# Hymba encoder layer: attention, pooling and FFN over prompt and sample streams

A Trainium2 kernel in Tile, and a series of changes to it. Each change is traced through the code, then its result is given.

The kernel runs one encoder layer over a prompt stream of 512 tokens and a sample stream of 1024. For each it computes modulation columns, the input projection, attention, pooling, the output projection and a squared-ReLU FFN. TensorE multiplies fp32 values, many of them split into F32R high and low parts, into PSUM; ScalarE and VectorE evacuate, normalise and split, GpSimd takes some elementwise work, and DMAs pass `q_d`, `a_d`, `p_d` and `x1_d` through DRAM. Python generators are interleaved by `weave`, which advances background work such as `attention` and `gemv_cols` at a fractional rate per foreground step. Order comes from data dependences and from tile slots: a tile takes a slot of its tag at its first write and keeps it until all its traced accesses are done.

## The inputs

The reference program's inputs, by name, type and shape:

~~~text
x_prompt: float32 [1, 512, 1024]
x_sample: float32 [1, 1024, 1024]
c_prompt: float32 [1, 1024]
c_sample: float32 [1, 1024]
w_ada: float32 [1, 1024, 6144]
b_ada: float32 [1, 6144]
g_pre_mix: float32 [1, 1024]
g_post_mix: float32 [1, 1024]
g_pre_mlp: float32 [1, 1024]
g_post_mlp: float32 [1, 1024]
w_in: float32 [1, 1024, 1280]
g_q: float32 [1, 64]
g_k: float32 [1, 64]
w_pool: float32 [1, 4, 128, 128]
pool_scale: float32 [1, 512]
w_out: float32 [1, 1024, 1024]
w_ff1: float32 [1, 1024, 4096]
w_ff2: float32 [1, 4096, 1024]
~~~

## The kernel

This version passes the check below.

~~~python
from contextlib import ExitStack
import concourse.bass as bass
import concourse.tile as tile
from concourse import mybir
from concourse._compat import with_exitstack
F32 = mybir.dt.float32
F32R = mybir.dt.float32r
I32 = mybir.dt.int32
BF16 = mybir.dt.bfloat16
AF = mybir.ActivationFunctionType
AL = mybir.AluOpType
AX = mybir.AxisListType
PSUM = bass.MemoryType.PSUM
KB = 8
NFB = 32
EPS = 1e-6
PG = ()
MAGIC = float(0x5F3759DF)
V_GPM, V_GQM, V_GPL, V_GQL, V_PS, V_B, V_C = 0, 8, 16, 24, 32, 36, 84
NV = 100
def weave(fg, bgs):
    credit = [0.0] * len(bgs)
    for _ in fg:
        for i, (bg, rate) in enumerate(bgs):
            credit[i] += rate
            while credit[i] >= 1.0:
                credit[i] -= 1.0
                next(bg, None)
def drain(g):
    for _ in g:
        pass
def chain(*gs):
    for g in gs:
        yield from g
@with_exitstack
def hymba_encoder_layer(ctx, tc, xp, xs, ns_, vec, gqk, rope, edge, ident_in, w_ada_c,
                        w_in_k, w_in, w_pool, w_out, w_ff1, w_ff2, yp, ys):
    nc = tc.nc
    T = {0: 512, 1: 1024}
    NH = {0: 1, 1: 2}
    X = {0: xp, 1: xs}
    Y = {0: yp, 1: ys}
    def open_pool(name, bufs=1, **kw):
        g = tc.tile_pool(name=name, bufs=bufs, reuse_waits="tile", **kw)
        p = g.__enter__()
        return p, (lambda: g.__exit__(None, None, None))
    def open_each(prefix, n, **kw):
        ps = [open_pool(f"{prefix}{i}", **kw) for i in range(n)]
        def close():
            for _, c in reversed(ps):
                c()
        return [p for p, _ in ps], close
    const = ctx.enter_context(tc.tile_pool(name="const", bufs=1))
    rpool = ctx.enter_context(tc.tile_pool(name="rpool", bufs=2))
    st_p = ctx.enter_context(tc.tile_pool(name="stats", bufs=2))
    dram = ctx.enter_context(tc.tile_pool(name="dram", bufs=1, space=bass.MemoryType.DRAM))
    ps_mm = ctx.enter_context(tc.tile_pool(name="ps_mm", bufs=2, space=PSUM))
    ps_s = ctx.enter_context(tc.tile_pool(name="ps_s", bufs=1, space=PSUM))
    ps_t = ctx.enter_context(tc.tile_pool(name="ps_t", bufs=2, space=PSUM))
    ps_x = ctx.enter_context(tc.tile_pool(name="ps_x", bufs=1, space=PSUM))
    ps_m = ctx.enter_context(tc.tile_pool(name="ps_m", bufs=1, space=PSUM))
    q_d = {c: dram.tile([4, 64, 2, 2, T[c]], F32, name=f"q_d{c}") for c in (0, 1)}
    a_d = {c: dram.tile([4, 2, 2, 64, T[c]], F32, name=f"a_d{c}") for c in (0, 1)}
    p_d = {c: dram.tile([4, 128, T[c]], F32, name=f"p_d{c}") for c in (0, 1)}
    x1_d = {c: dram.tile([8, 128, T[c]], F32, name=f"x1_d{c}") for c in (0, 1)}
    dma = nc.sync.dma_start
    put = nc.scalar.dma_start
    vt = const.tile([128, NV], F32, name="vt")
    dma(vt, vec)
    ident = const.tile([128, 128], F32, name="ident")
    dma(ident, ident_in)
    ones = const.tile([128, 128], F32, name="ones")
    nc.vector.memset(ones, 1.0)
    mod = const.tile([128, 48, 2], F32, name="mod")
    a_mix = const.tile([128, KB, 2], F32, name="a_mix")
    a_mlp = const.tile([128, KB, 2], F32, name="a_mlp")
    gg_mix = const.tile([128, KB, 2], F32, name="gg_mix")
    gg_mlp = const.tile([128, KB, 2], F32, name="gg_mlp")
    edge_t = const.tile([128, 4, 2, 8], F32, name="edge_t")
    wp = const.tile([128, 4, 128], F32, name="wp")
    def bvec(off, n):
        return vt[:, off:off + n].unsqueeze(2).to_broadcast([128, n, 2])
    sc = const.tile([128, 2, KB], F32, name="sc")
    cvt = vt[:, V_C:V_C + 16].rearrange("p (c k) -> p c k", c=2)
    nc.scalar.activation(out=sc, in_=cvt, func=AF.Exp, scale=-1.0)
    nc.vector.tensor_scalar(sc, sc, 1.0, None, op0=AL.add)
    nc.vector.reciprocal(sc, sc)
    nc.vector.tensor_tensor(sc, sc, cvt, AL.mult)
    def load_raw(src, n=1024):
        r = rpool.tile([128, 1024], F32, tag="raw", name="raw")
        dma(r[:, :n], src)
        return r
    wp_ = [None]
    def load_w(src, n=1024, dst=None):
        r = load_raw(src, n)
        if dst is None:
            fh, fl = (wp_[0].tile([128, 1024], F32R, tag=t, name=t)[:, :n] for t in ("wh", "wl"))
        else:
            fh, fl = dst()
        nc.scalar.activation(out=fh, in_=r[:, :n], func=AF.Copy)
        nc.vector.tensor_tensor(fl, r[:, :n], fh.bitcast(F32), AL.subtract)
        return tuple(f.rearrange("p (k m) -> p k m", m=128) for f in (fh, fl))
    w_seq = []
    w_ready = []
    AHEAD = 2
    def next_w():
        while w_seq and len(w_ready) < AHEAD + 1:
            w_ready.append(load_w(*w_seq.pop(0)))
        return w_ready.pop(0)
    def mm_tile():
        return ps_mm.tile([128, 512], F32, tag="mm", name="mm")
    def block(ps, wh, wl, acts, ks=range(KB)):
        for i, k in enumerate(ks):
            ah, al = acts[k]
            nc.tensor.matmul(ps, lhsT=wh[:, k, :], rhs=ah, start=(i == 0), stop=False)
            nc.tensor.matmul(ps, lhsT=wh[:, k, :], rhs=al, start=False, stop=False)
            nc.tensor.matmul(ps, lhsT=wl[:, k, :], rhs=ah, start=False, stop=(i == len(ks) - 1))
            if i % 2 or i == len(ks) - 1:
                yield
    def rsqrt_small(out, ms, shape, pool, tag):
        t = pool.tile(shape, F32, tag=tag + "t", name="rs_t")
        nc.vector.tensor_scalar(out.bitcast(I32), ms.bitcast(I32), -0.5, MAGIC, op0=AL.mult, op1=AL.add)
        for _ in range(3):
            nc.vector.tensor_tensor(t, out, out, AL.mult)
            nc.vector.scalar_tensor_tensor(t, t, -0.5, ms, op0=AL.mult, op1=AL.mult)
            nc.vector.scalar_tensor_tensor(out, t, 1.5, out, op0=AL.add, op1=AL.mult)
    def norm_bc(ms, n=4):
        rs = st_p.tile([128, n], F32, tag="nv_rs", name="nv_rs")
        rsqrt_small(rs, ms, [128, n], st_p, "nv")
        r = ps_m.tile([128, n * 128], F32, tag="m", name="nv_r")
        for j in range(n):
            nc.tensor.matmul(r[:, j * 128:(j + 1) * 128], lhsT=rs[:, j:j + 1].to_broadcast([128, 128]),
                             rhs=ident, start=True, stop=True)
        rt = st_p.tile([128, n * 128], F32, tag="nv_R", name="nv_R")
        nc.scalar.activation(out=rt, in_=r, func=AF.Copy)
        return rt
    def square_sums(m, sq, first, last):
        n = m.shape[1]
        for j in range(n):
            nc.tensor.matmul(m[:, j, :], lhsT=sq[:, j * 128:(j + 1) * 128], rhs=ones[:, 0:m.shape[2]],
                             start=first and j == 0, stop=last and j == n - 1)
    def sums_tile(n=4):
        return ps_m.tile([128, n, 128], F32, tag="m", name="nv_m")
    def norm_sums(m):
        n = m.shape[1]
        ms = st_p.tile([128, n], F32, tag="nv_ms", name="nv_ms")
        nc.vector.tensor_scalar(ms, m[:, :, 0], 1.0 / 1024.0, EPS, op0=AL.mult, op1=AL.add)
        return norm_bc(ms, n)
    def norm_vec(sqs):
        m = sums_tile(sqs[0].shape[1] // 128)
        for i, sq in enumerate(sqs):
            square_sums(m, sq, i == 0, i == len(sqs) - 1)
        return norm_sums(m)
    def sumsq_add(ss, src, m, eng):
        sq = ss if m == 0 else st_p.tile([128, 512], F32, tag="sq", name="sq")[:, :src.shape[-1]]
        nc.scalar.activation(out=sq, in_=src, func=AF.Square)
        if 0 < m < KB - 1:
            eng.tensor_tensor(ss, ss, sq, AL.add)
        return sq
    def modulate(xt, R, a, sh, hh, hl):
        nc.vector.tensor_tensor(xt, xt, R, AL.mult)
        nc.scalar.activation(out=xt, in_=xt, func=AF.Identity, bias=sh, scale=a)
        nc.scalar.activation(out=hh, in_=xt, func=AF.Copy)
        nc.vector.tensor_tensor(hl, xt, hh.bitcast(F32), AL.subtract)
    def gemv_part(c, jb, r, cb, out):
        nc.vector.tensor_tensor_reduce(out=out, in0=r, in1=cb, op0=AL.mult, op1=AL.add,
                                       scale=1.0, scalar=0.0, accum_out=mod[:, jb, c:c + 1])
    def mod_mix(c, k):
        mc = mod[:, k:k + 9:8, c]
        nc.vector.tensor_tensor(mc, mc, vt[:, V_B + k:V_B + k + 9:8], AL.add)
        nc.vector.scalar_tensor_tensor(a_mix[:, k, c:c + 1], mod[:, 8 + k, c:c + 1], 1.0,
                                       vt[:, V_GPM + k:V_GPM + k + 1], op0=AL.add, op1=AL.mult)
    def gemv_cols(c, cb, lo=16, hi=48, pool=None, on_pool=()):
        for jb in range(lo, hi):
            if pool is None:
                r = load_raw(w_ada_c[jb])
            else:
                r = pool.tile([128, 1024], F32, tag="g", name="g", bufs=1)
                dma(r, w_ada_c[jb])
            if jb % 8 in on_pool:
                nc.gpsimd.tensor_tensor(r, r, cb, AL.mult)
                yield
                with tc.issue_after(last_act[0]):
                    nc.scalar.activation(out=r, in_=r, func=AF.Copy, accum_out=mod[:, jb, c:c + 1])
            else:
                gemv_part(c, jb, r, cb, r)
            if jb % 8 == 7:
                j0 = jb - 7
                mc = mod[:, j0:j0 + 8, c]
                nc.vector.tensor_tensor(mc, mc, vt[:, V_B + j0:V_B + j0 + 8], AL.add)
                if j0 == 16:
                    nc.vector.tensor_tensor(gg_mix[:, :, c], mc, vt[:, V_GQM:V_GQM + 8], AL.mult)
                if j0 == 32:
                    nc.vector.scalar_tensor_tensor(a_mlp[:, :, c], mc, 1.0, vt[:, V_GPL:V_GPL + 8],
                                                   op0=AL.add, op1=AL.mult)
                if j0 == 40:
                    nc.vector.tensor_tensor(gg_mlp[:, :, c], mc, vt[:, V_GQL:V_GQL + 8], AL.mult)
            yield
    def make_cb(c, cb):
        for hf in range(2):
            m = ps_m.tile([128, 512], F32, tag="m", name="cbm")
            for k in range(4):
                kb = hf * 4 + k
                nc.tensor.matmul(m[:, k * 128:(k + 1) * 128],
                                 lhsT=sc[:, c, kb:kb + 1].to_broadcast([128, 128]), rhs=ident,
                                 start=True, stop=True)
            nc.scalar.activation(out=cb[:, hf * 512:(hf + 1) * 512], in_=m, func=AF.Copy)
    attc, attc_close = open_pool("attc", side="right")
    inp, inp_close = open_pool("inp", side="right")
    attp, attp_close = open_pool("attp", side="right")
    pq, pq_close = open_pool("pq", side="right")
    pa, pa_close = open_pool("pa")
    pb, pb_close = open_pool("pb")
    pc, pc_close = open_each("pc", 3)
    pd, pd_close = open_pool("pd")
    ac = {0: attp, 1: attc}
    vst = {c: ac[c].tile([128, T[c] // 128, 2, 2, 64], F32R, name=f"vst{c}") for c in (1, 0)}
    kst = {c: ac[c].tile([128, 2, T[c]], F32, name=f"kst{c}") for c in (1, 0)}
    cb0 = inp.tile([128, 1024], F32, name="cb0")
    tabs = inp.tile([128, 4, 8, 64], F32, name="tabs")
    def tmp(name, tag):
        return inp.tile([128, 512], F32, tag=tag, name=name, bufs=1 if tag == "ub" else 2)
    def setup_rest():
        dma(edge_t, edge)
        dma(wp.rearrange("p g d -> p (g d)"), w_pool)
        gt = tmp("gt", "y")
        dma(gt[:, 0:128], gqk.partition_broadcast(128))
        nc.vector.tensor_scalar(gt[:, 0:64], gt[:, 0:64], 0.125, None, op0=AL.mult)
        cst = tmp("cs", "t2")
        dma(cst, rope)
        cs = cst.rearrange("p (a b d) -> p a b d", a=2, b=8)
        def gb(lo):
            return gt[:, lo:lo + 32].unsqueeze(1).to_broadcast([128, 8, 32])
        for qk in range(2):
            o = 64 * qk
            nc.gpsimd.tensor_tensor(tabs[:, 2 * qk, :, 0:32], cs[:, 0], gb(o), AL.mult)
            nc.gpsimd.tensor_tensor(tabs[:, 2 * qk, :, 32:64], cs[:, 0], gb(o + 32), AL.mult)
            nc.gpsimd.tensor_scalar(tabs[:, 2 * qk + 1, :, 0:32], cs[:, 1], -1.0, None, op0=AL.mult)
            nc.gpsimd.tensor_tensor(tabs[:, 2 * qk + 1, :, 0:32], tabs[:, 2 * qk + 1, :, 0:32], gb(o + 32), AL.mult)
            nc.gpsimd.tensor_tensor(tabs[:, 2 * qk + 1, :, 32:64], cs[:, 1], gb(o), AL.mult)
    R_t = {}
    h_t = {}
    n_post = [0]
    s2 = ps_s.tile([128, 1024], F32, tag="s", name="s2")
    def pre_norm(hf):
        ms = st_p.tile([128, 4], F32, tag="pn_ms", name="pn_ms")
        for j in range(4):
            x = raw_tile()
            dma(x, ns_[hf * 4 + j])
            nc.scalar.activation(out=x, in_=x, func=AF.Square, accum_out=ms[:, j:j + 1])
            yield
        nc.vector.tensor_scalar(ms, ms, 1.0 / 1024.0, EPS, op0=AL.mult, op1=AL.add)
        R_t[1, hf] = norm_bc(ms)
        yield
    def raw_tile():
        return rpool.tile([128, 1024], F32, tag="raw", name="raw")
    def make_h(c, hf, pool):
        R = R_t[c, hf]
        for k in range(KB):
            hh = pool[k].tile([128, 512], F32R, name=f"hh{hf}_{k}")
            hl = pool[k].tile([128, 512], F32R, name=f"hl{hf}_{k}")
            if k % 2 == 0:
                x2 = raw_tile().rearrange("p (k t) -> p k t", k=2)
                dma(x2, X[c][k:k + 2, :, hf * 512:(hf + 1) * 512].rearrange("k p t -> p k t"))
            modulate(x2[:, k % 2], R, a_mix[:, k, c:c + 1], mod[:, k, c:c + 1], hh, hl)
            h_t[c, hf, k] = (hh, hl)
            yield
    last_act = [None]
    def evac(ps, t=None):
        t = st_p.tile([128, 512], F32, tag="ss", name="xT") if t is None else t
        last_act[0] = nc.scalar.activation(out=t, in_=ps, func=AF.Copy).ins
        return t
    def natural(xT, pool=None, tag="t", out=None):
        t = (pool or ps_t).tile([128, 512], F32, tag=tag, name="nat") if out is None else out
        for j in range(4):
            nc.tensor.transpose(t[:, j * 128:(j + 1) * 128], xT[:, j * 128:(j + 1) * 128], ident)
        return t
    def qk_post(c, hf, xT, blk):
        is_q = blk < 4
        n_post[0] += 1
        t = natural(xT, ps_m, "m") if n_post[0] % 2 else natural(xT, out=s2[:, 512:1024])
        yield
        sq = st_p.tile([128, 512], F32, tag="sq", name="sqh")
        nc.scalar.activation(out=sq, in_=t, func=AF.Square)
        ms = st_p.tile([128, 8], F32, tag="qms", name="qms")
        nc.vector.tensor_reduce(ms, sq.rearrange("p (g d) -> p g d", d=64), AX.X, AL.add)
        nc.vector.tensor_scalar(ms, ms, 1.0 / 64.0, EPS, op0=AL.mult, op1=AL.add)
        rs = st_p.tile([128, 8], F32, tag="qrs", name="qrs")
        rsqrt_small(rs, ms, [128, 8], st_p, "q")
        yield
        y = tmp("y", "y")
        nc.vector.tensor_tensor(y.rearrange("p (g d) -> p g d", d=64), t.rearrange("p (g d) -> p g d", d=64),
                                rs.unsqueeze(2).to_broadcast([128, 8, 64]), AL.mult)
        b0 = hf * 4
        tC = tabs[:, 0 if is_q else 2, b0:b0 + 4, :].unsqueeze(2).to_broadcast([128, 4, 2, 64])
        tS = tabs[:, 1 if is_q else 3, b0:b0 + 4, :].unsqueeze(2).to_broadcast([128, 4, 2, 64])
        t2 = tmp("t2", "t2")
        y4, b4 = (z.rearrange("p (j h d) -> p j h d", j=4, h=2) for z in (y, t2))
        nc.vector.tensor_tensor(b4[:, :, :, 0:32], y4[:, :, :, 32:64], tS[:, :, :, 0:32], AL.mult)
        nc.vector.tensor_tensor(b4[:, :, :, 32:64], y4[:, :, :, 0:32], tS[:, :, :, 32:64], AL.mult)
        nc.vector.tensor_tensor(y4, y4, tC, AL.mult)
        nc.vector.tensor_tensor(y, y, t2, AL.add)
        yield
        tt = natural(y)
        hl = inp.tile([128, 2, 512], F32R, tag="rh", name="rh", bufs=2)
        nc.scalar.activation(out=hl[:, 0], in_=tt, func=AF.Copy)
        nc.vector.tensor_tensor(hl[:, 1], tt, hl[:, 0].bitcast(F32), AL.subtract)
        sl = slice(hf * 512, (hf + 1) * 512)
        if is_q:
            for h in range(2):
                put(q_d[c][blk, :, h, :, sl], hl[h * 64:h * 64 + 64].bitcast(F32))
        else:
            for p in range(2):
                for h in range(2):
                    put(kst[c][p * 64:p * 64 + 64, h, sl], hl[h * 64:h * 64 + 64, p].bitcast(F32))
        yield
    def v_post(c, hf, xT):
        t = natural(xT)
        tv = t.rearrange("p (j h d) -> p j h d", j=4, h=2)
        vh = vst[c][:, hf * 4:hf * 4 + 4, :, 0, :]
        vl = vst[c][:, hf * 4:hf * 4 + 4, :, 1, :]
        nc.scalar.activation(out=vh, in_=tv, func=AF.Copy)
        nc.vector.tensor_tensor(vl, tv, vh.bitcast(F32), AL.subtract)
        yield
    u_t = {}
    def u_evac(c, hf, ps, g):
        n = T[c]
        if hf == 0:
            u = pq.tile([128, 8 + 512 + 8], F32, name=f"up{g}") if c == 0 else \
                inp.tile([128, 8 + 1024 + 8], F32, tag="u", name="u", bufs=1)
            nc.gpsimd.memset(u[:, 0:8], 0.0)
            nc.gpsimd.memset(u[:, 8 + n:16 + n], 0.0)
            u_t[c, g] = u
        nc.scalar.activation(out=u_t[c, g][:, 8 + hf * 512:8 + (hf + 1) * 512], in_=ps, func=AF.Copy)
    def u_post(c, g):
        u = u_t[c, g]
        w = 2 << g
        hw = w // 2
        for f in range(NH[c]):
            t0 = f * 512
            cur, off, width, step = u, 8 + t0 - hw, 512 + w - 1, 1
            for lv in range(g + 1):
                width -= step
                nx = inp.tile([128, 528], F32, tag=f"pl{lv % 2}", name="pl", bufs=1)
                (nc.gpsimd if c and lv == 0 else nc.vector).tensor_tensor(nx[:, :width], cur[:, off:off + width],
                                                              cur[:, off + step:off + step + width], AL.add)
                cur, off = nx, 0
                step *= 2
                yield
            mx = tmp("mx", "ub")
            uc = u[:, 8 + t0:8 + t0 + 512]
            nc.vector.scalar_tensor_tensor(mx, cur[:, :512], 1.0 / w, uc, op0=AL.mult, op1=AL.subtract)
            if f == 0:
                nc.vector.tensor_tensor(mx[:, 0:hw], cur[:, 0:hw], edge_t[:, g, 0, 0:hw], AL.mult)
                nc.vector.tensor_tensor(mx[:, 0:hw], mx[:, 0:hw], uc[:, 0:hw], AL.subtract)
            if f == NH[c] - 1 and hw > 1:
                e0 = 512 - (hw - 1)
                nc.vector.tensor_tensor(mx[:, e0:512], cur[:, e0:512], edge_t[:, g, 1, 0:hw - 1], AL.mult)
                nc.vector.tensor_tensor(mx[:, e0:512], mx[:, e0:512], uc[:, e0:512], AL.subtract)
            for _ in range(1 + 2 * c):
                yield
            pp = ps_m.tile([128, 512], F32, tag="m", name="pp")
            nc.tensor.matmul(pp, lhsT=wp[:, g, :], rhs=mx, start=True, stop=True)
            po = st_p.tile([128, 512], F32, tag="sq", name="po")
            nc.scalar.activation(out=po, in_=pp, func=AF.Copy, scale=vt[:, V_PS + g:V_PS + g + 1])
            put(p_d[c][g, :, t0:t0 + 512], po)
            yield
    STRIPES = (4, 5, 0, 1, 2, 3, 6, 7, 8, 9)
    def in_proj_p():
        pss = [mm_tile() for _ in range(2)]
        pss += [ps_t.tile([128, 512], F32, tag="t", name="tb") for _ in range(2)]
        pss += [s2[:, 0:512], s2[:, 512:1024], ps_x.tile([128, 512], F32, tag="x", name="xb")]
        hp = []
        ss = st_p.tile([128, 512], F32, tag="ss", name="ss")
        for k in range(KB):
            t = pd.tile([128, 512], F32, name=f"hp{k}")
            dma(t, xp[k])
            hp.append(t)
        for k in range(KB):
            if k == 0:
                nc.scalar.activation(out=ss, in_=hp[k], func=AF.Square)
            else:
                sq = st_p.tile([128, 512], F32, tag="sq", name="sq")
                nc.scalar.activation(out=sq, in_=hp[k], func=AF.Square)
                nc.vector.tensor_tensor(ss, ss, sq, AL.add)
        R = norm_vec([ss])
        make_cb(0, cb0)
        make_cb(1, cb1)
        for k in range(KB):
            g = []
            for jb in (k, 8 + k):
                r = pa.tile([128, 1024], F32, tag="ga", name="ga", bufs=5)
                dma(r, w_ada_c[jb])
                junk = inp.tile([128, 1024], BF16, tag="u", name="junk", bufs=1)
                gemv_part(0, jb, r, cb0, junk)
                g.append((jb, r))
            w = pb.tile([128, 7, 128], F32, name=f"pw{k}")
            dma(w.rearrange("p b m -> p (b m)"), w_in_k[k])
            mod_mix(0, k)
            nc.vector.tensor_tensor(hp[k], hp[k], R, AL.mult)
            nc.scalar.activation(out=hp[k], in_=hp[k], func=AF.Identity, bias=mod[:, k, 0:1], scale=a_mix[:, k, 0:1])
            for i in range(7):
                nc.tensor.matmul(pss[i], lhsT=w[:, i, :], rhs=hp[k], start=(k == 0), stop=(k == KB - 1))
                yield
            for jb, r in g:
                gemv_part(1, jb, r, cb1, r)
            mod_mix(1, k)
        xs_ = {}
        for i in (2, 3, 0, 4, 5, 1):
            xs_[STRIPES[i]] = evac(pss[i], pq.tile([128, 512], F32, name=f"xp{i}"))
        u_evac(0, 0, pss[6], 0)
        yield
        posts.append(qk_post(0, 0, xs_[4], 4))
        posts.append(qk_post(0, 0, xs_[0], 0))
        posts.append(v_post(0, 0, xs_[5]))
        posts.append(u_post(0, 0))
        rp = run_posts()
        for g in range(1, 4):
            w = pc[g - 1].tile([128, 8, 128], F32, name=f"pu{g}")
            dma(w, w_in[6 + g].rearrange("p k m -> p (k m)"))
            ps = mm_tile()
            for k in range(KB):
                nc.tensor.matmul(ps, lhsT=w[:, k, :], rhs=hp[k], start=(k == 0), stop=(k == KB - 1))
                if k % 2:
                    next(rp, None)
                yield
            u_evac(0, 0, ps, g)
            posts.append(u_post(0, g))
        for b in (1, 2, 3):
            posts.append(qk_post(0, 0, xs_[b], b))
        for _ in rp:
            yield
    S_IN = (4, 5, 9, 0, 8, 1, 7, 2, 6, 3)
    def in_proj_s():
        pend = []
        ws = {}
        for blk, hf in [(b, f) for f in range(2) for b in S_IN[:3]] + [(b, f) for b in S_IN[3:] for f in range(2)]:
            if hf == 0:
                ws[blk] = next_w()
            wh, wl = ws[blk]
            ps = mm_tile()
            for _ in block(ps, wh, wl, [h_t[1, hf, k] for k in range(KB)]):
                if pend and next(pend[0], 1) == 1:
                    pend.pop(0)
                yield
            if blk < 5:
                pend.append(qk_post(1, hf, evac(ps), blk))
            elif blk == 5:
                pend.append(v_post(1, hf, evac(ps)))
            else:
                u_evac(1, hf, ps, blk - 6)
                if hf == 1:
                    pend.append(u_post(1, blk - 6))
        while pend:
            drain(pend.pop(0))
            yield
    def attention(c, pool):
        n = T[c]
        nkb = n // 128
        ns = n // 512
        units = [(qb, j) for j in range(4) for qb in range(nkb)]
        state = {}
        def qk(u, h):
            qb, j = units[u]
            kv = j // 2
            if h == 0:
                qc = 1
                if qb % qc == 0:
                    q2 = pool.tile([128, 2, 2, qc * 128], F32, tag="q", name="q", bufs=2)
                    for dup in range(2):
                        dma(q2[dup * 64:dup * 64 + 64],
                                            q_d[c][j, :, :, :, qb * 128:(qb + qc) * 128])
                    state["q"] = q2
                q = state["q"][:, :, :, qb % qc * 128:qb % qc * 128 + 128].bitcast(F32R)
                ph = pool.tile([128, nkb, 2, 128], F32R, tag="ph", name="ph", bufs=2)
                pl = pool.tile([128, nkb, 2, 128], F32R, tag="pl", name="pl", bufs=2)
                state[u] = {"q": q, "ph": ph, "pl": pl}
            q = state[u]["q"]
            s = ps_s.tile([128, 1024], F32, tag="s", name="s") if c else s2
            for f in range(ns):
                for p in range(2):
                    nc.tensor.matmul(s[:, f * 512:(f + 1) * 512], lhsT=q[:, h, p, :],
                                     rhs=kst[c][:, kv, f * 512:(f + 1) * 512].bitcast(F32R),
                                     start=(p == 0), stop=(p == 1))
            mx = st_p.tile([128, 1], F32, tag="amx", name="amx", bufs=3)
            den = st_p.tile([128, 1], F32, tag="aden", name="aden", bufs=3)
            nc.vector.tensor_reduce(mx, s[:, :n], AX.X, AL.max, negate=True)
            pr = pool.tile([128, n], F32, tag="p", name="p", bufs=3)
            nc.scalar.activation(out=pr, in_=s[:, :n], func=AF.Exp, bias=mx, accum_out=den)
            nc.vector.reciprocal(den, den)
            nc.vector.tensor_scalar(pr, pr, den, None, op0=AL.mult)
            state[u][h] = pr
        def tr(u, h, f):
            pr = state[u][h]
            t = ps_t.tile([128, 4, 128], F32, tag="t", name="pT")
            for k in range(4):
                nc.tensor.transpose(t[:, k, :], pr[:, (4 * f + k) * 128:(4 * f + k + 1) * 128], ident)
            hi = state[u]["ph"][:, 4 * f:4 * f + 4, h, :]
            lo = state[u]["pl"][:, 4 * f:4 * f + 4, h, :]
            nc.scalar.activation(out=hi, in_=t, func=AF.Copy)
            nc.vector.tensor_tensor(lo, t, hi.bitcast(F32), AL.subtract)
        def pv(u):
            qb, j = units[u]
            kv = j // 2
            st = state.pop(u)
            x = ps_x.tile([128, 2, 128], F32, tag="x", name="x")
            for k in range(nkb):
                v = vst[c][:, k, kv].rearrange("p a d -> p (a d)")
                nc.tensor.matmul(x, lhsT=v, rhs=st["ph"][:, k], start=(k == 0), stop=False)
                nc.tensor.matmul(x, lhsT=v, rhs=st["pl"][:, k], start=False, stop=(k == nkb - 1))
                if k % 4 == 3:
                    yield
            ao = pool.tile([128, 2, 128], F32, tag="ao", name="ao", bufs=2)
            nc.scalar.activation(out=ao, in_=x, func=AF.Copy)
            put(a_d[c][j].rearrange("h p d t -> (p d) h t")[:, :, qb * 128:(qb + 1) * 128], ao)
        nu = len(units)
        for i in range(2 * nu + 3):
            if i < 2 * nu:
                qk(i // 2, i % 2)
                yield
            if 1 <= i <= 2 * nu:
                for f in range(ns):
                    tr((i - 1) // 2, (i - 1) % 2, f)
                    yield
            if i >= 3 and i % 2 == 1:
                yield from pv((i - 3) // 2)
    ss_t = {}
    acc = {}
    hb = {}
    ring = [[], 0]
    land_ = [None, 0]
    def land():
        return land_[0].tile([128, 512], F32, tag="x", name="x", bufs=land_[1])
    def pair():
        pools, n = ring
        ring[1] += 1
        n %= sum(b for _, b in pools)
        for i, (pool, b) in enumerate(pools):
            if n < b:
                return tuple(pool.tile([128, 512], F32R, tag=f"f{t}{i}", name=f"f{t}", bufs=b) for t in "hl")
            n -= b
    def hi_lo(c, hf):
        return [(t[:, 0], t[:, 1]) for t in hb[c, hf]]
    def out_proj(c, hf):
        sl = slice(hf * 512, (hf + 1) * 512)
        acts = {}
        for k in (4, 5, 6, 7, 0, 1, 2, 3):
            if k < 4:
                if k < 2:
                    r, r2 = acc[c, hf][2 * k:2 * k + 2]
                else:
                    t = raw_tile()
                    r, r2 = t[:, 0:512], t[:, 512:1024]
                for p, z in enumerate((r, r2)):
                    for h in range(2):
                        dma(z[h * 64:h * 64 + 64], a_d[c][k, h, p, :, sl])
                nc.gpsimd.tensor_tensor(r, r, r2, AL.add)
            else:
                r = acc[c, hf][k]
                dma(r, p_d[c][k - 4, :, sl])
            hh, hl = pair()
            nc.scalar.activation(out=hh, in_=r, func=AF.Copy)
            nc.vector.tensor_tensor(hl, r, hh.bitcast(F32), AL.subtract)
            acts[k] = (hh, hl)
        yield
        ss = st_p.tile([128, 512], F32, tag="ss", name="ss")
        for m in range(KB):
            wh, wl = next_w()
            ps = mm_tile()
            yield from block(ps, wh, wl, acts, ks=(4, 5, 6, 7, 0, 1, 2, 3))
            nc.scalar.activation(out=acc[c, hf][m], in_=ps, func=AF.Copy)
            sq = sumsq_add(ss, acc[c, hf][m], m, nc.gpsimd)
        ss_t[c, hf] = ss, sq
    def out_post(c, hf):
        sl = slice(hf * 512, (hf + 1) * 512)
        R = norm_vec(ss_t[c, hf])
        yield
        sqs = []
        if c == 0:
            sums = sums_tile()
        else:
            ss = st_p.tile([128, 512], F32, tag="ss", name="ss2")
        for m in range(KB):
            mx = acc[c, hf][m]
            xt = land()
            dma(xt, X[c][m, :, sl])
            nc.vector.scalar_tensor_tensor(mx, mx, gg_mix[:, m, c:c + 1], R, op0=AL.mult, op1=AL.mult)
            (nc.gpsimd if m % 2 and c == 0 else nc.vector).tensor_tensor(mx, mx, xt, AL.add)
            put(x1_d[c][m, :, sl], mx)
            if c == 0:
                nc.scalar.activation(out=xt, in_=mx, func=AF.Square)
                sqs.append(xt)
                if m > 1:
                    square_sums(sums, sqs[m - 2], m == 2, False)
            else:
                sq = sumsq_add(ss, mx, m, nc.gpsimd)
            yield
        if c == 0:
            for m in (KB - 2, KB - 1):
                square_sums(sums, sqs[m], False, m == KB - 1)
            R2 = norm_sums(sums)
        else:
            R2 = norm_vec([ss, sq])
        yield
        for m, (hh, hl) in enumerate(hi_lo(c, hf)):
            modulate(acc[c, hf][m], R2, a_mlp[:, m, c:c + 1], mod[:, 24 + m, c:c + 1], hh, hl)
            yield
    def ffn_ops(c, groups, split):
        allh = [(hf, 0, 512) for hf in range(NH[c])]
        ops = []
        g0 = done = 0
        def ff1(fb, hfs):
            ops.append(((w_ff1[fb],), fb, None, hfs))
        for gi, G in enumerate(groups):
            first, last = gi == 0, gi == len(groups) - 1
            if first and split:
                for h in allh:
                    for fb in range(G):
                        ff1(fb, [h])
                done = G
            while done < min(g0 + G + 1, NFB):
                ff1(done, allh)
                done += 1
            if last and split:
                for h in allh[:-1] + [(NH[c] - 1, 0, 256), (NH[c] - 1, 256, 256)]:
                    for m in range(KB):
                        w = None
                        if h[0] == 0:
                            w = (w_ff2[m, :, g0:g0 + G, :], G * 128) + \
                                ((lambda m=m: tuple(hb[c, 0][m][:, i, :G * 128] for i in range(2)),) if m > 2 else ())
                        ops.append((w, None, (m, g0, G, first, last), [h]))
            else:
                for m in range(KB):
                    ops.append(((w_ff2[m, :, g0:g0 + G, :], G * 128), None, (m, g0, G, first, last), allh))
            g0 += G
        return ops
    def ffn(c, pool, ops, fin, last_group):
        f_t = {}
        kept = {}
        for w, fb, cols, hfs in ops:
            if w is None:
                wh, wl = kept[cols[0]]
            else:
                wh, wl = next_w()
            for hf, t0, n in hfs:
                ps = mm_tile()[:, :n]
                if fb is not None:
                    yield from block(ps, wh, wl, hi_lo(c, hf))
                    r = land() if c == 0 else pool.tile([128, 512], F32, tag="r", name="r", bufs=2)
                    fh, fl = pair()
                    last_act[0] = nc.scalar.activation(out=r, in_=ps, func=AF.Relu).ins
                    nc.scalar.activation(out=fh, in_=r, func=AF.Square)
                    nc.gpsimd.tensor_tensor(r, r, r, AL.mult)
                    nc.vector.tensor_tensor(fl, r, fh.bitcast(F32), AL.subtract)
                    f_t[fb, hf] = (fh, fl)
                    continue
                m, g0, G, first, last = cols
                if last and (m, hf) == (0, 0):
                    last_group()
                sl = slice(t0, t0 + n)
                a = acc[c, hf][m][:, sl]
                yield from block(ps, wh, wl, [tuple(f[:, sl] for f in f_t[g0 + i, hf]) for i in range(G)], range(G))
                if first:
                    nc.scalar.activation(out=a, in_=ps, func=AF.Copy)
                else:
                    nc.vector.tensor_tensor(a, a, ps, AL.add)
                if last:
                    kept[m] = wh, wl
                    if m == 0 and t0 == 0:
                        ss_t[c, hf] = st_p.tile([128, 512], F32, tag="ss", name="ssf")
                    ss = ss_t[c, hf][:, sl]
                    sq = sumsq_add(ss, a, m, nc.vector)
                    if m == KB - 1:
                        fin((c, hf, [ss, sq], t0, n))
    def finish(c, hf, sqs, t0=0, n=512, lands=4):
        sl = slice(hf * 512 + t0, hf * 512 + t0 + n)
        g = 512 // n
        steps = range(0, KB, g)
        xts = {}
        def load(m):
            xts[m] = land()
            dma(xts[m].rearrange("p (m t) -> p m t", m=g), x1_d[c][m:m + g, :, sl].rearrange("m p t -> p m t"))
        for m in steps[:lands]:
            load(m)
        R = norm_vec(sqs)
        yield
        for m in steps:
            if m not in xts:
                load(m)
            for i in range(g):
                a = acc[c, hf][m + i][:, t0:t0 + n]
                xt = xts[m][:, i * n:i * n + n]
                out = a if g == 1 else xt
                gg = gg_mlp[:, m + i, c:c + 1]
                if (m + i) % (2 if g == 1 else 3) == 1:
                    nc.scalar.activation(out=a, in_=a, func=AF.Copy, scale=gg)
                    nc.gpsimd.tensor_tensor(a, a, R, AL.mult)
                    nc.gpsimd.tensor_tensor(out, a, xt, AL.add)
                else:
                    nc.vector.scalar_tensor_tensor(a, a, gg, R, op0=AL.mult, op1=AL.mult)
                    nc.vector.tensor_tensor(out, a, xt, AL.add)
                yield
                yield
            dma(Y[c][m:m + g, :, sl].rearrange("m p t -> p m t"),
                (a if g == 1 else xts[m]).rearrange("p (m t) -> p m t", m=g))
    posts = []
    def run_posts():
        while posts:
            for _ in posts.pop(0):
                yield
    cb1 = pa.tile([128, 1024], F32, name="cb1")
    ip = in_proj_p()
    for _ in range(20):
        next(ip)
    setup_rest()
    weave(ip, [(chain(pre_norm(0), pre_norm(1)), 0.32)])
    for z in (pd_close, pc_close, pb_close, pa_close):
        z()
    pq_close()
    wpool = ctx.enter_context(tc.tile_pool(name="wpool", bufs=3, reuse_waits="tile"))
    wp_[0] = wpool
    hs0, hs0_close = open_each("hs0", KB)
    hs1, hs1_close = open_each("hs1", KB)
    drain(make_h(1, 0, hs0))
    w_seq += [(w_in[b],) for b in S_IN]
    w_seq += [(w_out[m],) for m in range(KB)]
    p_ops = ffn_ops(0, [7, 7, 6, 6, 6], False)
    w_seq += [op[0] for op in p_ops]
    w_seq += [(w_out[m],) for _ in range(2) for m in range(KB)]
    s_ops = ffn_ops(1, [5, 5, 5, 5, 4, 4, 4], True)
    w_seq += [op[0] for op in s_ops if op[0]]
    for _ in range(3):
        w_ready.append(load_w(*w_seq.pop(0)))
    drain(make_h(1, 1, hs1))
    att0, att0_close = open_pool("att0", side="right")
    bg = attention(0, att0)
    gv = gemv_cols(0, cb0, 16, 40, inp, PG)
    weave(in_proj_s(), [(bg, 1.35), (gv, 0.2)])
    drain(bg)
    drain(gv)
    att0_close()
    attp_close()
    inp_close()
    hs1_close()
    hs0_close()
    def hb_tiles(pools, name):
        return [p.tile([128, 2, 512], F32R, name=f"{name}{i}") for i, p in enumerate(pools)]
    def acc_tiles(pools, name):
        return [p.tile([128, 512], F32, name=f"{name}{i}") for i, p in enumerate(pools)]
    ea, ea_close = open_each("ea", KB)
    eb, eb_close = open_each("eb", KB)
    hb[0, 0] = hb[1, 1] = hb_tiles(ea, "hA")
    acc[0, 0] = acc[1, 1] = acc_tiles(eb, "accA")
    f0, f0_close = open_pool("f0")
    ring[:] = [(f0, 8)], 0
    land_[:] = f0, 4
    att1, att1_close = open_pool("att1", side="right")
    bg = attention(1, att1)
    cb = f0.tile([128, 1024], F32, name="cb")
    weave(out_proj(0, 0), [(bg, 0.5)])
    def gemv_rest():
        make_cb(0, cb)
        yield from gemv_cols(0, cb, 40)
        make_cb(1, cb)
        yield from gemv_cols(1, cb)
    gv = gemv_rest()
    fin = []
    weave(out_post(0, 0), [(bg, 1.5)])
    weave(ffn(0, f0, p_ops, fin.append, lambda: None), [(bg, 1.0), (gv, 0.2)])
    drain(bg)
    drain(gv)
    att1_close()
    attc_close()
    f0_close()
    fa, fa_close = open_pool("fa", side="right")
    ed, ed_close = open_each("ed", KB, side="right")
    fb, fb_close = open_pool("fb", side="right")
    ec, ec_close = open_each("ec", KB)
    f1, f1_close = open_pool("f1")
    hb[1, 0] = hb_tiles(ec, "hB")
    acc[1, 0] = acc_tiles(ed, "accB")
    ring[:] = [(fa, 8), (fb, 4)], 0
    land_[:] = f1, 4
    weave(out_proj(1, 0), [(finish(*fin.pop()), 0.7)])
    weave(out_proj(1, 1), [(out_post(1, 0), 0.7)])
    op = out_post(1, 1)
    fin = []
    right = [fb_close]
    def last_group():
        right.pop()()
        fx, fx_close = open_pool("fx", side="right")
        right.append(fx_close)
        land_[:] = fx, 8
    def finished(a):
        fin.append(finish(*a, lands=8))
    for _ in chain(ffn(1, f1, s_ops, finished, last_group), [0]):
        next(op, None)
        if fin and next(fin[0], 1) == 1:
            fin.pop(0)
    drain(op)
    for f in fin:
        drain(f)
    for z in (f1_close, ec_close, right[0], ed_close, fa_close, eb_close, ea_close):
        z()
_ORDER = ["xp", "xs", "ns_", "vec", "gqk", "rope", "edge", "ident", "w_ada_c", "w_in_k", "w_in", "w_pool",
          "w_out", "w_ff1", "w_ff2"]
def _layout(i):
    import numpy as np
    def a(name):
        return np.asarray(i[name])
    def cols(v):
        return v.reshape(-1, 128).T
    def xt(v):
        return v[0].T.reshape(8, 128, -1)
    def stat(w):
        k, m = w.shape
        return w.reshape(k // 128, 128, m // 128, 128).transpose(2, 1, 0, 3)
    w_ada = a("w_ada")[0]
    w_in = a("w_in")[0]
    rows = (np.arange(1024) // 64).astype(np.float32)
    colp = (np.arange(1024) % 64).astype(np.float32)
    inv = (np.float32(1.0) / (np.float32(10000.0) ** (np.arange(16, dtype=np.float32) / np.float32(16)))).astype(np.float32)
    ang = np.concatenate([rows[:, None] * inv, colp[:, None] * inv], axis=1).astype(np.float32)
    rope = np.stack([np.cos(ang), np.sin(ang)]).astype(np.float32).reshape(2, 8, 128, 32).transpose(2, 0, 1, 3)
    edge = np.ones((128, 4, 2, 8), np.float32)
    for g in range(4):
        hw = 1 << g
        for t in range(hw):
            edge[:, g, 0, t] = np.float32(1.0) / np.float32(t + hw)
        for t in range(hw - 1):
            edge[:, g, 1, t] = np.float32(1.0) / np.float32(2 * hw - 1 - t)
    out = {
        "xp": xt(a("x_prompt")), "xs": xt(a("x_sample")),
        "ns_": a("x_sample")[0].reshape(8, 128, 1024),
        "vec": np.concatenate([cols(a(n)[0]) for n in ("g_pre_mix", "g_post_mix", "g_pre_mlp", "g_post_mlp",
                                                       "pool_scale", "b_ada", )]
                              + [cols(a("c_prompt")[0]), cols(a("c_sample")[0])], axis=1),
        "gqk": np.concatenate([a("g_q")[0], a("g_k")[0]]).reshape(1, 128)[0],
        "rope": rope.reshape(128, 512), "edge": edge, "ident": np.eye(128, dtype=np.float32),
        "w_ada_c": w_ada.T.reshape(48, 128, 1024),
        "w_in_k": w_in[:, np.concatenate([np.arange(128) + 128 * b for b in (4, 5, 0, 1, 2, 3, 6)])]
        .reshape(8, 128, 896),
        "w_in": stat(w_in), "w_pool": a("w_pool")[0].transpose(1, 0, 2).reshape(128, 512),
        "w_out": stat(a("w_out")[0]), "w_ff1": stat(a("w_ff1")[0]), "w_ff2": stat(a("w_ff2")[0]),
    }
    return {k: np.ascontiguousarray(v) for k, v in out.items()}
def kernel(**inputs):
    import numpy as np
    import concourse.bacc as bacc
    from concourse.bass_utils import run_bass_kernel_spmd
    arrs = _layout(inputs)
    nc = bacc.Bacc("TRN2", target_bir_lowering=False, num_devices=1)
    feed, args = {}, []
    for n in _ORDER:
        feed[f"in_{n}"] = arrs[n]
        args.append(nc.dram_tensor(f"in_{n}", arrs[n].shape, mybir.dt.from_np(arrs[n].dtype), kind="ExternalInput").ap())
    for n, t in (("yp", 512), ("ys", 1024)):
        args.append(nc.dram_tensor(f"out_{n}", (8, 128, t), F32, kind="ExternalOutput").ap())
    with tile.TileContext(nc) as tc:
        hymba_encoder_layer(tc, *args)
    r = run_bass_kernel_spmd(nc, [feed], core_ids=[0])
    res = r.results[0]
    return tuple(np.ascontiguousarray(res[f"out_{n}"].reshape(1024, t).T[None])
                 for n, t in (("yp", 512), ("ys", 1024)))
~~~

## The check

Each version is built for the chip and then run in the instruction-level simulator with its race detector on. The run must end, and the outputs must be finite and agree with the reference within bounds. A version can fail by a data race (a PSUM bank conflict among them), a semaphore race, a deadlock, NaN or inf, wrong values, a read of memory that it has not written, or a refusal by the build. The simulator fills memory that was never written with NaN and refuses most reads of bytes that still belong to an earlier tile. Tile gives a tile its slot at its first write; tiles of one tag take their slots in the order in which the code first writes them, while other ready work may be reordered; a deadlock over slots is found when the kernel is built.

## Change 1, to the kernel above

~~~diff
--- before.py
+++ after.py
@@ -14,7 +14,6 @@
 KB = 8
 NFB = 32
 EPS = 1e-6
-PG = ()
 MAGIC = float(0x5F3759DF)
 V_GPM, V_GQM, V_GPL, V_GQL, V_PS, V_B, V_C = 0, 8, 16, 24, 32, 36, 84
 NV = 100
@@ -163,27 +162,23 @@
         nc.scalar.activation(out=hh, in_=xt, func=AF.Copy)
         nc.vector.tensor_tensor(hl, xt, hh.bitcast(F32), AL.subtract)
     def gemv_part(c, jb, r, cb, out):
-        nc.vector.tensor_tensor_reduce(out=out, in0=r, in1=cb, op0=AL.mult, op1=AL.add,
-                                       scale=1.0, scalar=0.0, accum_out=mod[:, jb, c:c + 1])
+        return nc.vector.tensor_tensor_reduce(out=out, in0=r, in1=cb, op0=AL.mult, op1=AL.add,
+                                              scale=1.0, scalar=0.0, accum_out=mod[:, jb, c:c + 1])
     def mod_mix(c, k):
         mc = mod[:, k:k + 9:8, c]
         nc.vector.tensor_tensor(mc, mc, vt[:, V_B + k:V_B + k + 9:8], AL.add)
         nc.vector.scalar_tensor_tensor(a_mix[:, k, c:c + 1], mod[:, 8 + k, c:c + 1], 1.0,
                                        vt[:, V_GPM + k:V_GPM + k + 1], op0=AL.add, op1=AL.mult)
-    def gemv_cols(c, cb, lo=16, hi=48, pool=None, on_pool=()):
+    def gemv_cols(c, cb, lo=16, hi=48, pool=None):
         for jb in range(lo, hi):
             if pool is None:
                 r = load_raw(w_ada_c[jb])
             else:
                 r = pool.tile([128, 1024], F32, tag="g", name="g", bufs=1)
                 dma(r, w_ada_c[jb])
-            if jb % 8 in on_pool:
-                nc.gpsimd.tensor_tensor(r, r, cb, AL.mult)
-                yield
-                with tc.issue_after(last_act[0]):
-                    nc.scalar.activation(out=r, in_=r, func=AF.Copy, accum_out=mod[:, jb, c:c + 1])
-            else:
-                gemv_part(c, jb, r, cb, r)
+            ins = gemv_part(c, jb, r, cb, r)
+            if pool is not None:
+                tc.keep_in_program_order(ins)
             if jb % 8 == 7:
                 j0 = jb - 7
                 mc = mod[:, j0:j0 + 8, c]
@@ -265,10 +260,9 @@
             modulate(x2[:, k % 2], R, a_mix[:, k, c:c + 1], mod[:, k, c:c + 1], hh, hl)
             h_t[c, hf, k] = (hh, hl)
             yield
-    last_act = [None]
     def evac(ps, t=None):
         t = st_p.tile([128, 512], F32, tag="ss", name="xT") if t is None else t
-        last_act[0] = nc.scalar.activation(out=t, in_=ps, func=AF.Copy).ins
+        nc.scalar.activation(out=t, in_=ps, func=AF.Copy)
         return t
     def natural(xT, pool=None, tag="t", out=None):
         t = (pool or ps_t).tile([128, 512], F32, tag=tag, name="nat") if out is None else out
@@ -359,7 +353,7 @@
                 nc.vector.tensor_tensor(mx[:, e0:512], mx[:, e0:512], uc[:, e0:512], AL.subtract)
             for _ in range(1 + 2 * c):
                 yield
-            pp = ps_m.tile([128, 512], F32, tag="m", name="pp")
+            pp = ps_t.tile([128, 512], F32, tag="t", name="pp")
             nc.tensor.matmul(pp, lhsT=wp[:, g, :], rhs=mx, start=True, stop=True)
             po = st_p.tile([128, 512], F32, tag="sq", name="po")
             nc.scalar.activation(out=po, in_=pp, func=AF.Copy, scale=vt[:, V_PS + g:V_PS + g + 1])
@@ -416,7 +410,7 @@
         posts.append(u_post(0, 0))
         rp = run_posts()
         for g in range(1, 4):
-            w = pc[g - 1].tile([128, 8, 128], F32, name=f"pu{g}")
+            w = pc[3 - g].tile([128, 8, 128], F32, name=f"pu{g}")
             dma(w, w_in[6 + g].rearrange("p k m -> p (k m)"))
             ps = mm_tile()
             for k in range(KB):
@@ -432,7 +426,7 @@
             yield
     S_IN = (4, 5, 9, 0, 8, 1, 7, 2, 6, 3)
     def in_proj_s():
-        pend = []
+        pend, pend_u = [], []
         ws = {}
         for blk, hf in [(b, f) for f in range(2) for b in S_IN[:3]] + [(b, f) for b in S_IN[3:] for f in range(2)]:
             if hf == 0:
@@ -440,19 +434,24 @@
             wh, wl = ws[blk]
             ps = mm_tile()
             for _ in block(ps, wh, wl, [h_t[1, hf, k] for k in range(KB)]):
-                if pend and next(pend[0], 1) == 1:
-                    pend.pop(0)
+                for q in (pend, pend_u, pend_u):
+                    if q and next(q[0], 1) == 1:
+                        q.pop(0)
                 yield
             if blk < 5:
                 pend.append(qk_post(1, hf, evac(ps), blk))
             elif blk == 5:
                 pend.append(v_post(1, hf, evac(ps)))
             else:
+                while pend_u and hf == 0:
+                    drain(pend_u.pop(0))
                 u_evac(1, hf, ps, blk - 6)
                 if hf == 1:
-                    pend.append(u_post(1, blk - 6))
-        while pend:
-            drain(pend.pop(0))
+                    pend_u.append(u_post(1, blk - 6))
+        while pend or pend_u:
+            for q in (pend, pend_u):
+                if q and next(q[0], 1) == 1:
+                    q.pop(0)
             yield
     def attention(c, pool):
         n = T[c]
@@ -488,7 +487,10 @@
             pr = pool.tile([128, n], F32, tag="p", name="p", bufs=3)
             nc.scalar.activation(out=pr, in_=s[:, :n], func=AF.Exp, bias=mx, accum_out=den)
             nc.vector.reciprocal(den, den)
-            nc.vector.tensor_scalar(pr, pr, den, None, op0=AL.mult)
+            if h == 0:
+                nc.scalar.activation(out=pr, in_=pr, func=AF.Copy, scale=den)
+            else:
+                nc.vector.tensor_scalar(pr, pr, den, None, op0=AL.mult)
             state[u][h] = pr
         def tr(u, h, f):
             pr = state[u][h]
@@ -648,7 +650,7 @@
                     yield from block(ps, wh, wl, hi_lo(c, hf))
                     r = land() if c == 0 else pool.tile([128, 512], F32, tag="r", name="r", bufs=2)
                     fh, fl = pair()
-                    last_act[0] = nc.scalar.activation(out=r, in_=ps, func=AF.Relu).ins
+                    nc.scalar.activation(out=r, in_=ps, func=AF.Relu)
                     nc.scalar.activation(out=fh, in_=r, func=AF.Square)
                     nc.gpsimd.tensor_tensor(r, r, r, AL.mult)
                     nc.vector.tensor_tensor(fl, r, fh.bitcast(F32), AL.subtract)
@@ -734,8 +736,10 @@
     drain(make_h(1, 1, hs1))
     att0, att0_close = open_pool("att0", side="right")
     bg = attention(0, att0)
-    gv = gemv_cols(0, cb0, 16, 40, inp, PG)
-    weave(in_proj_s(), [(bg, 1.35), (gv, 0.2)])
+    gv = gemv_cols(0, cb0, 16, 40, inp)
+    gv = chain([0] * 6, gv)
+    bg = chain([0] * 6, bg)
+    weave(in_proj_s(), [(bg, 1.2), (gv, 0.3)])
     drain(bg)
     drain(gv)
     att0_close()
~~~

The change advances `u_post` through its own list `pend_u`, moves `pp` to `ps_t`, pins `gemv_part`, reverses the `pc` pools and retimes the weave. Two things are to be checked: whether every read of the single `u` buffer is traced before `u_evac` first writes the next one, and whether each `pp` finds a slot of tag `t` whose last reader is traced before it.

`u_post(1, g)` is queued only after the half-1 `u_evac`, and it holds every read of that `u`. Before the next half-0 `u_evac` stands `while pend_u and hf == 0:` with `drain(pend_u.pop(0))`, which exhausts the list. All reads of the old `u` are therefore traced before the memset that takes the single slot.

Tag `t` of `ps_t` has two slots. The two `tb` tiles are evacuated before any post runs. `natural(y)`, the `natural(xT)` of `v_post`, `pT` and `pp` are each written and read between two yields, `pp` by the activation into `po`. Whichever list advances next, the holder's last reader is already traced. `po` and `sqh` share `sq` in the same one-step manner.

The pinned `gemv_part` first appears at call 7 of `gv`; at rate 0.3 that is yield 24, the end of the sixth block. The two weights loaded ahead wait for blocks `(4, 1)` and `(5, 1)`, traced fourth and fifth, so VectorE work before the pin waits on nothing behind it; each later load waits for blocks already traced.

Verdict: it passes the check.

Result: the version passed the check.

## Change 2, on top of change 1

This one passes the check and is taken as given; a later change starts from it.

~~~diff
--- before.py
+++ after.py
@@ -410,7 +410,7 @@
         posts.append(u_post(0, 0))
         rp = run_posts()
         for g in range(1, 4):
-            w = pc[3 - g].tile([128, 8, 128], F32, name=f"pu{g}")
+            w = pc[g - 1].tile([128, 8, 128], F32, name=f"pu{g}")
             dma(w, w_in[6 + g].rearrange("p k m -> p (k m)"))
             ps = mm_tile()
             for k in range(KB):
~~~

## Change 3, to the kernel above

~~~diff
--- before.py
+++ after.py
@@ -15,6 +15,7 @@
 NFB = 32
 EPS = 1e-6
 PG = ()
+LIN = True
 MAGIC = float(0x5F3759DF)
 V_GPM, V_GQM, V_GPL, V_GQL, V_PS, V_B, V_C = 0, 8, 16, 24, 32, 36, 84
 NV = 100
@@ -63,6 +64,18 @@
     a_d = {c: dram.tile([4, 2, 2, 64, T[c]], F32, name=f"a_d{c}") for c in (0, 1)}
     p_d = {c: dram.tile([4, 128, T[c]], F32, name=f"p_d{c}") for c in (0, 1)}
     x1_d = {c: dram.tile([8, 128, T[c]], F32, name=f"x1_d{c}") for c in (0, 1)}
+    pe_last = [None]
+    class PE:
+        def __getattr__(self, n):
+            f = getattr(nc.tensor, n)
+            def g(*a, **k):
+                r = f(*a, **k)
+                if pe_last[0] is not None and LIN:
+                    tc.add_manual_dep(r.ins, pe_last[0], mybir.DependencyInfo(mybir.DependencyClass.NoSync, mybir.DependencyReason.DATA), reason="order")
+                pe_last[0] = r.ins.name
+                return r
+            return g
+    tensor = PE()
     dma = nc.sync.dma_start
     put = nc.scalar.dma_start
     vt = const.tile([128, NV], F32, name="vt")
@@ -112,9 +125,9 @@
     def block(ps, wh, wl, acts, ks=range(KB)):
         for i, k in enumerate(ks):
             ah, al = acts[k]
-            nc.tensor.matmul(ps, lhsT=wh[:, k, :], rhs=ah, start=(i == 0), stop=False)
-            nc.tensor.matmul(ps, lhsT=wh[:, k, :], rhs=al, start=False, stop=False)
-            nc.tensor.matmul(ps, lhsT=wl[:, k, :], rhs=ah, start=False, stop=(i == len(ks) - 1))
+            tensor.matmul(ps, lhsT=wh[:, k, :], rhs=ah, start=(i == 0), stop=False)
+            tensor.matmul(ps, lhsT=wh[:, k, :], rhs=al, start=False, stop=False)
+            tensor.matmul(ps, lhsT=wl[:, k, :], rhs=ah, start=False, stop=(i == len(ks) - 1))
             if i % 2 or i == len(ks) - 1:
                 yield
     def rsqrt_small(out, ms, shape, pool, tag):
@@ -129,7 +142,7 @@
         rsqrt_small(rs, ms, [128, n], st_p, "nv")
         r = ps_m.tile([128, n * 128], F32, tag="m", name="nv_r")
         for j in range(n):
-            nc.tensor.matmul(r[:, j * 128:(j + 1) * 128], lhsT=rs[:, j:j + 1].to_broadcast([128, 128]),
+            tensor.matmul(r[:, j * 128:(j + 1) * 128], lhsT=rs[:, j:j + 1].to_broadcast([128, 128]),
                              rhs=ident, start=True, stop=True)
         rt = st_p.tile([128, n * 128], F32, tag="nv_R", name="nv_R")
         nc.scalar.activation(out=rt, in_=r, func=AF.Copy)
@@ -137,7 +150,7 @@
     def square_sums(m, sq, first, last):
         n = m.shape[1]
         for j in range(n):
-            nc.tensor.matmul(m[:, j, :], lhsT=sq[:, j * 128:(j + 1) * 128], rhs=ones[:, 0:m.shape[2]],
+            tensor.matmul(m[:, j, :], lhsT=sq[:, j * 128:(j + 1) * 128], rhs=ones[:, 0:m.shape[2]],
                              start=first and j == 0, stop=last and j == n - 1)
     def sums_tile(n=4):
         return ps_m.tile([128, n, 128], F32, tag="m", name="nv_m")
@@ -201,7 +214,7 @@
             m = ps_m.tile([128, 512], F32, tag="m", name="cbm")
             for k in range(4):
                 kb = hf * 4 + k
-                nc.tensor.matmul(m[:, k * 128:(k + 1) * 128],
+                tensor.matmul(m[:, k * 128:(k + 1) * 128],
                                  lhsT=sc[:, c, kb:kb + 1].to_broadcast([128, 128]), rhs=ident,
                                  start=True, stop=True)
             nc.scalar.activation(out=cb[:, hf * 512:(hf + 1) * 512], in_=m, func=AF.Copy)
@@ -273,7 +286,7 @@
     def natural(xT, pool=None, tag="t", out=None):
         t = (pool or ps_t).tile([128, 512], F32, tag=tag, name="nat") if out is None else out
         for j in range(4):
-            nc.tensor.transpose(t[:, j * 128:(j + 1) * 128], xT[:, j * 128:(j + 1) * 128], ident)
+            tensor.transpose(t[:, j * 128:(j + 1) * 128], xT[:, j * 128:(j + 1) * 128], ident)
         return t
     def qk_post(c, hf, xT, blk):
         is_q = blk < 4
@@ -360,7 +373,7 @@
             for _ in range(1 + 2 * c):
                 yield
             pp = ps_m.tile([128, 512], F32, tag="m", name="pp")
-            nc.tensor.matmul(pp, lhsT=wp[:, g, :], rhs=mx, start=True, stop=True)
+            tensor.matmul(pp, lhsT=wp[:, g, :], rhs=mx, start=True, stop=True)
             po = st_p.tile([128, 512], F32, tag="sq", name="po")
             nc.scalar.activation(out=po, in_=pp, func=AF.Copy, scale=vt[:, V_PS + g:V_PS + g + 1])
             put(p_d[c][g, :, t0:t0 + 512], po)
@@ -400,7 +413,7 @@
             nc.vector.tensor_tensor(hp[k], hp[k], R, AL.mult)
             nc.scalar.activation(out=hp[k], in_=hp[k], func=AF.Identity, bias=mod[:, k, 0:1], scale=a_mix[:, k, 0:1])
             for i in range(7):
-                nc.tensor.matmul(pss[i], lhsT=w[:, i, :], rhs=hp[k], start=(k == 0), stop=(k == KB - 1))
+                tensor.matmul(pss[i], lhsT=w[:, i, :], rhs=hp[k], start=(k == 0), stop=(k == KB - 1))
                 yield
             for jb, r in g:
                 gemv_part(1, jb, r, cb1, r)
@@ -420,7 +433,7 @@
             dma(w, w_in[6 + g].rearrange("p k m -> p (k m)"))
             ps = mm_tile()
             for k in range(KB):
-                nc.tensor.matmul(ps, lhsT=w[:, k, :], rhs=hp[k], start=(k == 0), stop=(k == KB - 1))
+                tensor.matmul(ps, lhsT=w[:, k, :], rhs=hp[k], start=(k == 0), stop=(k == KB - 1))
                 if k % 2:
                     next(rp, None)
                 yield
@@ -479,7 +492,7 @@
             s = ps_s.tile([128, 1024], F32, tag="s", name="s") if c else s2
             for f in range(ns):
                 for p in range(2):
-                    nc.tensor.matmul(s[:, f * 512:(f + 1) * 512], lhsT=q[:, h, p, :],
+                    tensor.matmul(s[:, f * 512:(f + 1) * 512], lhsT=q[:, h, p, :],
                                      rhs=kst[c][:, kv, f * 512:(f + 1) * 512].bitcast(F32R),
                                      start=(p == 0), stop=(p == 1))
             mx = st_p.tile([128, 1], F32, tag="amx", name="amx", bufs=3)
@@ -648,7 +661,7 @@
                     yield from block(ps, wh, wl, hi_lo(c, hf))
                     r = land() if c == 0 else pool.tile([128, 512], F32, tag="r", name="r", bufs=2)
                     fh, fl = pair()
-                    last_act[0] = nc.scalar.activation(out=r, in_=ps, func=AF.Relu).ins
+                    nc.scalar.activation(out=r, in_=ps, func=AF.Relu)
                     nc.scalar.activation(out=fh, in_=r, func=AF.Square)
                     nc.gpsimd.tensor_tensor(r, r, r, AL.mult)
                     nc.vector.tensor_tensor(fl, r, fh.bitcast(F32), AL.subtract)
@@ -734,8 +747,10 @@
     drain(make_h(1, 1, hs1))
     att0, att0_close = open_pool("att0", side="right")
     bg = attention(0, att0)
-    gv = gemv_cols(0, cb0, 16, 40, inp, PG)
-    weave(in_proj_s(), [(bg, 1.35), (gv, 0.2)])
+    gv = gemv_cols(0, cb0, 16, 40, inp)
+    gv = chain([0] * 6, gv)
+    bg = chain([0] * 6, bg)
+    weave(in_proj_s(), [(bg, 1.2), (gv, 0.3)])
     drain(bg)
     drain(gv)
     att0_close()
~~~

The change routes most TensorE calls through a wrapper that links each to the one before it with `tc.add_manual_dep`, and retimes the `in_proj_s` weave. Two things are to be checked: whether the edge from `r.ins` to `pe_last[0]` places the newer instruction after the older, and whether that chain, with `tr` and `pv` outside it, agrees with the order in which PSUM slots are released.

`issue_after` queues the work of its block on the anchor's engine behind the anchor, by edges from those later instructions to the anchor. `tc.add_manual_dep(r.ins, pe_last[0], ...)` has that direction, from the new call to the previous name, so the newer instruction follows the older. This place holds.

`pend` gets 4 calls per block. After block `(8, 1)`, `u_post(1, 2)` is queued behind 11 calls; three blocks later, when `(7, 0)` reaches `u_evac`, it has had 1 of its 15. The memset of the new `u` needs the one `u` slot, held until the f = 1 `mx` reads the old `u`. That `mx` needs the one `ub` slot, held by the f = 0 `mx` until `pp` reads it. `pp` comes at call 7, behind 12 matmuls of block `(2, 0)`, and the chain makes it wait for them. Those need an `mm` slot; both are held by `(7, 0)` and `(7, 1)`, whose only readers are the activations of `u_evac` into the new `u`.

`tr` and `pv` touch none of `u`, `ub` or `mm`. The circle is closed, and nothing on it can start.

Verdict: it deadlocks.

Result: the version deadlocked.

~~~text
DeadlockException: Deadlock detected!
Tile u_2212 (needed by I-2213, InstMemset from kernel.py::344) is waiting for a slot of tag 'u' (without tag= or offset=, a tile's tag is its name) of pool 'inp' (bufs=1); all of that tag's slots are held by u_1797.
Tile mx_2421 (needed by I-2422, InstTensorScalarPtr from kernel.py::365) is waiting for a slot of tag 'ub' of pool 'inp' (bufs=1); all of that tag's slots are held by mx_2258.
Tile mm_2308 (needed by I-2309, InstMatmult from kernel.py::72) is waiting for a slot of tag 'mm' (without tag= or offset=, a tile's tag is its name) of pool 'ps_mm' (bufs=2); all of that tag's slots are held by mm_2116, mm_2216.
[cut]
~~~

## Change 4, on top of change 2

~~~diff
--- before.py
+++ after.py
@@ -737,9 +737,7 @@
     att0, att0_close = open_pool("att0", side="right")
     bg = attention(0, att0)
     gv = gemv_cols(0, cb0, 16, 40, inp)
-    gv = chain([0] * 6, gv)
-    bg = chain([0] * 6, bg)
-    weave(in_proj_s(), [(bg, 1.2), (gv, 0.3)])
+    weave(in_proj_s(), [(chain([0] * 6, bg), 1.2), (chain([0] * 6, gv), 0.3)])
     drain(bg)
     drain(gv)
     att0_close()
~~~

The change passes the six-step `chain` wrappers straight to `weave`, so that `bg` and `gv` keep naming the inner generators that `drain` receives. Two things are to be checked: whether `drain(gv)` resumes `gemv_cols` where `weave` left it, so that all columns through 39 and `a_mlp` are written, and whether `attention(0, att0)` has emitted every write of `a_d[0]` before `att0_close`.

The two wrappers are held only by the list passed to `weave`. When `weave` returns, they lose their last reference; Python closes a dropped suspended generator, and one standing in `yield from g` closes `g` too. `in_proj_s` yields 20 × 4 = 80 times, then 6 more for the last two `qk_post`. At 0.3 per yield the second wrapper gets 25 calls: 6 empty, then 19 columns, 16 to 34. `drain(gv)` meets a closed generator, so columns 35 to 39 are not traced.

`attention(0, att0)` has 32 + 32 + 16 = 80 yields and with the six empty steps needs 87 calls. At 1.2 per yield it gets 103, so its last `put` to `a_d[0]` precedes `att0_close`. This place holds.

`a_mlp[:, :, 0]` is written only under `if j0 == 32`, reached at `jb` = 39, and `gemv_rest` resumes stream 0 at column 40. `out_post(0, 0)` then calls `modulate` with `a_mlp[:, m, c:c + 1]` as `scale`, while its bias, columns 24 to 31, was written. The activation reads `a_mlp` bytes that were never written.

Verdict: it reads memory that it has not written, or goes out of bounds.

Result: the version read memory that it had not written, or went out of bounds.

~~~text
RuntimeError: Attempt to read data for sbuf tensor a_mlp_97 (id: 11) accessed memory that's uninitialized
~~~
